# A change to a kernel

A Trainium2 kernel in Tile. Each change is traced through the code before it is run; then its result is given, and at the end why.

## The inputs

From the reference program:

~~~python
D_MODEL = 2048
BATCH = 1
SEQ = 256
DEPTH = 2
CONV_DIM = D_MODEL // 2
CONV_WIDTH = 31
NSA_HEADS = 16
NSA_HEAD_DIM = 64
NSA_KV_HEADS = 4
NSA_GROUP = NSA_HEADS // NSA_KV_HEADS
N_BRANCH = 3
CMP_LEN = 32
CMP_STRIDE = 16
CMP_HIDDEN = 2 * NSA_HEAD_DIM
SEL_LEN = 64
SEL_TOPK = 16
WINDOW = 512
Q_BLOCK = 128
FORCE_BONUS = 1e3
NEG_INF = -1e30
POOL_WINDOWS = (2, 4, 8, 16)
POOL_GROUPS = len(POOL_WINDOWS)
POOL_DIM = D_MODEL // POOL_GROUPS
D_FF = 4 * D_MODEL
EPS = 1e-6
Q_COLS = NSA_HEADS * NSA_HEAD_DIM
KV_COLS = NSA_KV_HEADS * NSA_HEAD_DIM
GATE_COLS = NSA_HEADS * N_BRANCH
IN_COLS = 2 * CONV_DIM + Q_COLS + 2 * N_BRANCH * KV_COLS + GATE_COLS
N_EVEN = (DEPTH + 1) // 2
N_ODD = DEPTH // 2
kernel_name = "hybrid_conv_nsa_pool_block"
_drawn_inputs = setup_inputs
def setup_inputs(seed: int = 0) -> dict:
    key = jax.random.key(seed)
    ks = jax.random.split(key, 24)
    nrm = lambda k, shape, s: jax.random.normal(k, shape, jnp.float32) * s
    dh = NSA_HEAD_DIM
    return {
        "x": nrm(ks[0], (BATCH, SEQ, D_MODEL), 1.0),
        "mix_norm": 1.0 + nrm(ks[1], (DEPTH, D_MODEL), 0.02),
        "mlp_norm": 1.0 + nrm(ks[2], (DEPTH, D_MODEL), 0.02),
        "w_mlp_in": nrm(ks[3], (DEPTH, D_MODEL, D_FF), D_MODEL ** -0.5),
        "w_mlp_out": nrm(ks[4], (DEPTH, D_FF, D_MODEL), D_FF ** -0.5),
        "w_in": nrm(ks[5], (N_EVEN, D_MODEL, IN_COLS), D_MODEL ** -0.5),
        "w_out": nrm(ks[6], (N_EVEN, D_MODEL, D_MODEL), D_MODEL ** -0.5),
        "conv_w": nrm(ks[7], (N_EVEN, CONV_WIDTH, CONV_DIM), CONV_WIDTH ** -0.5),
        "conv_b": nrm(ks[8], (N_EVEN, CONV_DIM), 0.01),
        "conv_ln_g": 1.0 + nrm(ks[9], (N_EVEN, CONV_DIM), 0.02),
        "conv_ln_b": nrm(ks[10], (N_EVEN, CONV_DIM), 0.01),
        "cmp_pos_k": nrm(ks[11], (N_EVEN, CMP_LEN, dh), 0.1),
        "cmp_pos_v": nrm(ks[12], (N_EVEN, CMP_LEN, dh), 0.1),
        "cmp_k_w1": nrm(ks[13], (N_EVEN, CMP_LEN * dh, CMP_HIDDEN), (CMP_LEN * dh) ** -0.5),
        "cmp_k_w2": nrm(ks[14], (N_EVEN, CMP_HIDDEN, dh), CMP_HIDDEN ** -0.5),
        "cmp_v_w1": nrm(ks[15], (N_EVEN, CMP_LEN * dh, CMP_HIDDEN), (CMP_LEN * dh) ** -0.5),
        "cmp_v_w2": nrm(ks[16], (N_EVEN, CMP_HIDDEN, dh), CMP_HIDDEN ** -0.5),
        "pool_w": nrm(ks[17], (N_ODD, POOL_GROUPS, POOL_DIM, POOL_DIM), POOL_DIM ** -0.5),
        "pool_scale": 1.0 + nrm(ks[18], (N_ODD, D_MODEL), 0.02),
        "final_norm": 1.0 + nrm(ks[19], (D_MODEL,), 0.02),
    }
def setup_inputs(seed=0):
    import zlib
    import numpy as np
    out = dict(_drawn_inputs(seed))
    spreads = {}
    factors = {'mix_norm': 3.814,
     'conv_b': 20.045,
     'conv_ln_g': 22.73,
     'conv_ln_b': 52.198,
     'cmp_pos_k': 8.0,
     'pool_scale': 17.466,
     'final_norm': 8.496,
     'mlp_norm': 7.187,
     'cmp_pos_v': 7.582}
    for name, (base, spread) in spreads.items():
        noise = np.random.default_rng([zlib.crc32(name.encode()), seed]).standard_normal(out[name].shape)
        drawn = base * np.exp(spread * noise) if base else spread * noise
        out[name] = __import__('jax').numpy.asarray(drawn.astype(out[name].dtype))
    for name, factor in factors.items():
        out[name] = (out[name] * factor).astype(out[name].dtype)
    return out
~~~

## The kernel

This version passes the check below. Parts that the changes do not touch are left out, as marked.

~~~python
from contextlib import ExitStack
import numpy as np
import concourse.bass as bass
import concourse.tile as tile
from concourse import mybir
from concourse._compat import with_exitstack
F32 = mybir.dt.float32
F32R = mybir.dt.float32r
AF = mybir.ActivationFunctionType
ALU = mybir.AluOpType
AX = mybir.AxisListType.X
PSUM = bass.MemoryType.PSUM
P = 128
S = 256
D = 2048
FF = 8192
KT = D // P
CONV = 1024
CW = 31
HEADS = 16
DH = 64
NCMP = 15
EPS = 1e-6
NEG = -1e30
AHEAD_DMA = 2
AHEAD_SPLIT = 2
RAW_BUFS = 3
PLAIN = 3
WARM = 4
RHO, SLACK = 0.9, 2.0
W_BUFS = 3
LAST_TAP = (1, 0)
DENSE = 8
O_ORDER = ((0, 0), (1, 0), (0, 1), (1, 1), (2, 0), (2, 1), (3, 0), (3, 1))
V_MIX0, V_MIX1, V_MLP0, V_MLP1, V_CB, V_LNG, V_LNB, V_PK, V_PV, V_PS, V_GF = 0, 16, 32, 48, 64, 72, 80, 88, 104, 120, 136
POOL_W = (2, 4, 8, 16)
class Meter:
    def __init__(self, engine):
        self.engine, self.t = engine, 0.0
    def __getattr__(self, name):
        fn = getattr(self.engine, name)
        def call(*args, **kw):
            n = max(int(np.prod(x.shape[1:])) for x in args if hasattr(x, "shape"))
            self.t += 0.06 + n / 960 + (0.06 if name == "scalar_tensor_tensor" else 0)
            return fn(*args, **kw)
        return call
class Weights:
    def __init__(self, nc, vector, pool, src, n):
        self.vector = vector
        self.nc, self.pool, self.src, self.n = nc, pool, src, n
        self.raw, self.parts = {}, {}
        self.loaded = self.split = self.used = 0
        self.done, self.cut, self.lead, self.work, self.hold = 0.0, 2, 0, self.pieces(), True
    def load(self, pieces=1):
        t = self.pool.tile([P, D], F32, tag="raw", bufs=RAW_BUFS, name="wraw")
        n = D // pieces
        for i in range(pieces):
            self.nc.sync.dma_start(t[:, i * n:(i + 1) * n], self.src[self.loaded, :, i * n:(i + 1) * n])
            yield
        self.raw[self.loaded] = t
        self.loaded += 1
    def load_to(self, k):
        while self.loaded <= min(k, self.n - 1):
            for _ in self.load():
                pass
    def pieces(self):
        nc = self.nc
        while self.split < self.n:
            if self.split >= PLAIN:
                raw = self.raw.pop(self.split)
                hi = self.pool.tile([P, D], F32R, tag="whi", bufs=W_BUFS, name="whi")
                lo = self.pool.tile([P, D], F32R, tag="wlo", bufs=W_BUFS, name="wlo")
                self.parts[self.split] = (hi, lo)
                cut = self.cut
                for h in range(cut):
                    c = slice(h * (D // cut), (h + 1) * (D // cut))
                    nc.scalar.activation(hi[:, c], raw[:, c], AF.Copy)
                    self.done = (h + 0.5) / cut
                    yield
                    self.vector.tensor_sub(lo[:, c], raw[:, c], hi[:, c].bitcast(F32))
                    self.done = (h + 1) / cut
                    if h < cut - 1:
                        yield
            self.split += 1
            self.done = 0.0
            yield
    def advance(self, k):
        while not self.hold and self.split < self.n and self.split + self.done < k:
            next(self.work)
    def quarter(self, q):
        self.advance(self.used + AHEAD_SPLIT - 1 + (q + 1) / 4)
    def next(self, k=4):
        u = self.used
        self.used += 1
        self.load_to(u + AHEAD_SPLIT + AHEAD_DMA)
        self.advance(u + AHEAD_SPLIT + self.lead)
        parts = (self.raw.pop(u),) if u < PLAIN else self.parts.pop(u)
        return [t.rearrange("p (k f) -> p k f", k=k) for t in parts]
@with_exitstack
def trunk(ctx: ExitStack, tc: tile.TileContext, a: dict, out: bass.AP, dump: dict | None = None):
# ... lines 101 to 103 left out
    const = ctx.enter_context(tc.tile_pool(name="const", bufs=1, side="left"))
    wpool = ctx.enter_context(tc.tile_pool(name="wpool", bufs=1, side="left"))
    act = ctx.enter_context(tc.tile_pool(name="act", bufs=1, side="left"))
    vector = Meter(nc.vector)
    pe = [0.0]
    def mm(out, w, x, **kw):
        n = int(np.prod(x.shape[1:]))
        pe[0] += max(4 * n / 2400, 0.214) if x.dtype == F32 else max(n / 2400 + 0.0025, 0.107)
        nc.tensor.matmul(out, w, x, **kw)
    W = Weights(nc, vector, wpool, a["ws"], a["ws"].shape[0])
    xraw = act.tile([P, KT, S], F32, tag="xr", bufs=1, name="xraw")
    vec = const.tile([P, a["vec"].shape[1]], F32, name="vec")
    nc.scalar.dma_start(vec, a["vec"])
    first = W.load(4)
    for j in range(4):
        nc.sync.dma_start(xraw[:, 4 * j:4 * j + 4], a["xT"][:, 4 * j:4 * j + 4])
        next(first)
    for _ in first:
        pass
    W.load_to(RAW_BUFS - 1)
    ident = const.tile([P, P], F32, name="ident")
    nc.scalar.dma_start(ident, a["ident"])
    identr = const.tile([P, P], F32R, name="identr")
    neg_half = const.tile([P, 2], F32, name="neg_half")
    vector.memset(neg_half, -0.5)
    onesm = const.tile([P, P], F32, name="onesm")
    vector.memset(onesm, 1.0 / CONV)
    def rms(ss, scale=1.0 / D):
        ms = const.tile([P, 2], F32, tag="ms", bufs=2, name="ms")
        vector.tensor_scalar(ms, ss, scale, EPS, op0=ALU.mult, op1=ALU.add)
        r = const.tile([P, 2], F32, tag="r", bufs=2, name="r")
        nc.gpsimd.tensor_tensor(r, ms, neg_half, op=ALU.pow)
        return r
    def transpose(out, src):
        n = src.shape[0]
        pe[0] += 0.218
        nc.tensor.transpose(out, src, ident[0:n, 0:n])
    def split_evac(hi, lo, src):
        nc.scalar.activation(hi, src, AF.Copy)
        vector.tensor_sub(lo, src, hi.bitcast(F32))
    xT = [None] * 4
    x = None
    def split_x_tiles(dts, g0):
        for dt in dts:
            if dt % 4 == 0:
                xT[dt // 4] = act.tile([P, 4, 512], F32R, tag="xT", bufs=4, name="xT")
            nc.scalar.activation(xT[dt // 4][:, dt % 4, 0:256], x[:, dt], AF.Copy, scale=vec[:, g0 + dt:g0 + dt + 1])
        for dt in dts:
            t = xT[dt // 4][:, dt % 4]
            vector.scalar_tensor_tensor(t[:, 256:512], x[:, dt], vec[:, g0 + dt:g0 + dt + 1], t[:, 0:256].bitcast(F32),
                                        op0=ALU.mult, op1=ALU.subtract)
    with ExitStack() as mx:
        mix = mx.enter_context(tc.tile_pool(name="mix", bufs=1, side="right", reuse_waits="tile"))
        ps1 = mx.enter_context(ExitStack())
        ps = ps1.enter_context(tc.tile_pool(name="ps1", bufs=1, space=PSUM, reuse_waits="tile"))
        def acc1(n=256, dt=F32):
            return ps.tile([P, 512], dt, tag="acc", bufs=8, name="acc")[:, 0:n]
        zeros = mix.tile([P, 512], F32, tag="p", bufs=3, name="zeros")
        vector.memset(zeros, 0.0)
        for _ in range(WARM):
            mm(acc1(512), onesm, zeros, start=True, stop=True)
        def token_sum(src, out):
            for tok in range(2):
                mm(out[:, tok:tok + 1], src[:, tok * P:(tok + 1) * P], onesm[:, 0:1], start=(tok == 0), stop=True,
                   skip_group_check=True)
        def to_rows(src, t, out):
            for tok in range(2):
                transpose(t[:, tok * P:(tok + 1) * P], src[:, tok:tok + 1].to_broadcast([P, P]))
            nc.scalar.activation(out, t, AF.Copy)
        x32 = [mix.tile([P, 8, S], F32, tag="q8", bufs=2, name="x32") for _ in range(2)]
        sqt = mix.tile([P, 2, 4, S], F32, tag="e8", bufs=1, name="sq", padded_shape=[P, 2, 5, S])
        sq = [sqt[:, i] for i in range(2)]
        for j in range(4):
            xj = xraw[:, 4 * j:4 * j + 4]
            for dt in range(4 * j, 4 * j + 4):
                nc.scalar.activation(x32[j // 2][:, dt % 8], xraw[:, dt], AF.Copy,
                                     scale=vec[:, V_MIX0 + dt:V_MIX0 + dt + 1])
            vector.tensor_mul(sq[min(j, 1)], xj, xj)
# ... lines 182 to 186 left out
        r0 = const.tile([P, 2], F32, name="r0")
        rbc = mix.tile([P, S], F32, name="rbc")
        pss = acc1(2)
        def start_steps():
            yield lambda: (token_sum(sq[0][:, 0], pss), vector.tensor_copy(r0, rms(pss, CONV / D)))
            yield lambda: (to_rows(r0, acc1(), rbc), split_x())
        def split_x():
            lo = []
            for j in range(4):
                xn = xraw[:, 4 * j:4 * j + 4]
                vector.tensor_tensor(xn, x32[j // 2][:, 4 * (j % 2):4 * (j % 2) + 4],
                                        rbc[:, None].to_broadcast([P, 4, 256]), op=ALU.mult)
                t = act.tile([P, 4, 512], F32R, tag="xT", bufs=4, name="xT")
                nc.scalar.activation(t[:, :, 0:256], xn, AF.Copy)
                lo.append(lambda t=t, xn=xn: vector.tensor_sub(t[:, :, 256:512], xn, t[:, :, 0:256].bitcast(F32)))
                if j:
                    lo.pop(0)()
                xT[j] = t
            lo.pop(0)()
            W.hold = False
        cw = const.tile([P, 8, CW], F32, name="cw")
        nc.scalar.dma_start(cw, a["cw"])
        conv = None
        steps = [lambda: None] * 4 + list(start_steps())
        def pump(all=False):
            nonlocal conv
            while conv is not None and (all or vector.t < RHO * pe[0] + SLACK):
                what = next(conv, "end")
                if what == "end":
                    conv = None
                elif what == "wait":
                    return
        def beside(q):
            W.quarter(q)
            pump()
            if steps:
                steps.pop(0)()
        ln_steps = []
        def unit_cols(acc):
            w = W.next(16)
            for u in range(4):
                X = xT[u]
                for k in range(4):
                    kk_ = 4 * u + k
                    st, sp = kk_ == 0, kk_ == 15
                    if len(w) == 1:
                        mm(acc, w[0][:, kk_], x32[kk_ // 8][:, kk_ % 8], start=st, stop=sp)
                    else:
                        hi, lo = w
                        mm(acc, hi[:, kk_], X[:, k, 0:256], start=st, stop=False)
                        mm(acc, hi[:, kk_], X[:, k, 256:512], start=False, stop=False)
                        mm(acc, lo[:, kk_], X[:, k, 0:256], start=False, stop=sp)
                beside(u)
        def mm3_toks(acc, X, k, hi, lo, tok, first, last):
            xh, xl = X[:, k, tok * P:(tok + 1) * P], X[:, k, 256 + tok * P:256 + (tok + 1) * P]
            mm(acc, xh, hi, start=first, stop=False)
            mm(acc, xh, lo, start=False, stop=False)
            mm(acc, xl, hi, start=False, stop=last)
        csum = mix.tile([P, S], F32, name="csum")
        def conv_ops():
            for c0 in range(0, 8, 2):
                while c0 + 1 >= conv_ready:
                    yield "wait"
                for j in range(CW):
                    for ct in (c0, c0 + 1):
                        o, w = cacc[:, ct], cw[:, ct, j:j + 1]
                        if j == 0:
                            vector.tensor_scalar(o, cin[:, ct, 0:256], w, vec[:, V_CB + ct:V_CB + ct + 1],
                                                    op0=ALU.mult, op1=ALU.add)
                        else:
                            vector.scalar_tensor_tensor(o, cin[:, ct, j:j + 256], w, o, op0=ALU.mult, op1=ALU.add)
                        yield
                if c0 == 0:
                    vector.tensor_add(csum, cacc[:, 0], cacc[:, 1])
                else:
                    for ct in (c0, c0 + 1):
                        vector.tensor_add(csum, csum, cacc[:, ct])
                        yield
        conv = conv_ops()
        def glu(g, late_g, a, late_a, out):
            sg = mix.tile([P, 256], F32, tag="row", bufs=4, name="sg")
            if late_g:
                vector.tensor_mul(sg, g, rbc)
            nc.scalar.activation(sg, sg if late_g else g, AF.Sigmoid)
            if late_a:
                vector.tensor_mul(sg, sg, rbc)
            vector.tensor_mul(out, a, sg)
        conv_ready = 0
        for ct in range(8):
            g, a_ = acc1(), acc1()
            late = [W.used + i < PLAIN for i in range(2)]
            unit_cols(g)
            unit_cols(a_)
            if ct == 0:
                ctile = act.tile([P, 8 * 286 + 8 * 256], F32, tag="xr", bufs=1, name="ctile")
                cin = ctile[:, 0:8 * 286].rearrange("p (c t) -> p c t", c=8)
                cacc = ctile[:, 8 * 286:].rearrange("p (c t) -> p c t", c=8)
                nc.gpsimd.memset(cin[:, :, 0:30], 0.0)
            glu(g, late[0], a_, late[1], cin[:, ct, 30:286])
            conv_ready = ct + 1
        w1 = []
        for i in range(2):
            t = mix.tile([P, KT, P], F32, tag="q8", bufs=2, name="w1")
            nc.gpsimd.dma_start(t, a["cmp_w1"][i])
            w1.append(t)
        w2 = const.tile([P, 2, P], F32, name="w2")
        nc.gpsimd.dma_start(w2, a["cmp_w2"])
        wgl = []
        for i in range(2):
            t = mix.tile([P, 512], F32, tag="tt", bufs=3, name="wgl")[:, 0:384]
            nc.gpsimd.dma_start(t, a["wgl"][:, i * 384:(i + 1) * 384])
            wgl.append(t.rearrange("p (k f) -> p k f", k=8))
        kk = mix.tile([P, 2, 5, 256], F32, tag="e8", bufs=1, name="kk")
# ... lines 300 to 302 left out
        for pr in range(2):
            for i in range(2):
                acc = acc1()
                unit_cols(acc)
                for s in range(2):
                    src = acc[64 * s:64 * s + 64]
                    nc.scalar.activation(kk[0:64, pr, 2 * i + s], src, AF.Copy)
                    nc.scalar.activation(kk[64:128, pr, 2 * i + s, 0:255], src[:, 1:256], AF.Copy)
        kk2 = mix.tile([P, 2, 2, 2, 256], F32R, name="kk2")
        klo = mix.tile([P, 2, 2, 256], F32R, name="klo")
        v = mix.tile([P, 2, 2, 256], F32, name="v")
        def keys_values(br):
            for i in range(2):
                acc = acc1()
                unit_cols(acc)
                hi = mix.tile([P, 256], F32R, tag="row", bufs=4, name="khi")
                split_evac(hi, klo[:, i, br], acc)
                for h in range(2):
                    for o in range(2):
                        nc.scalar.activation(kk2[64 * o:64 * o + 64, i, h, br], hi[64 * h:64 * h + 64].bitcast(F32), AF.Copy)
            accs = [acc1() for _ in range(2)]
            for u in range(2):
                hi, lo = W.next(8)
                for tok in range(2):
                    for k in range(8):
                        mm3_toks(accs[tok], xT[2 * u + k // 4], k % 4, hi[:, k], lo[:, k], tok,
                                 u == 0 and k == 0, u == 1 and k == 7)
                        if k % 4 == 3:
                            beside(2 * tok + k // 4)
            for tok in range(2):
                nc.scalar.activation(v[:, br, tok], accs[tok], AF.Copy)
        hid = mix.tile([P, 2, 4, 16], F32, name="hid")
        wg = [None]
        def hidden_steps(i):
            pc = []
            def product(k0):
                if k0 == 0:
                    pc.append(acc1(75))
                for k in range(k0, k0 + 4):
                    mm(pc[0], w1[i][:, k], kk[:, i, :, 2 * k:2 * k + 225:16], start=(k == 0), stop=(k == KT - 1))
            def silu():
                pb = const.tile([P, 1], F32, tag="pb", bufs=2, name="pb")
                vector.tensor_copy(pb, pc[0][:, 60:61])
                hz = const.tile([P, 4, 15], F32, tag="hz", bufs=2, name="hz")
                vector.tensor_scalar(hz.rearrange("p g n -> p (g n)"), pc[0][:, 0:60], pb, None, op0=ALU.add)
                hs = const.tile([P, 4, 15], F32, tag="hs", bufs=2, name="hs")
                nc.scalar.activation(hs, hz, AF.Sigmoid)
                nc.gpsimd.memset(hid[:, i, :, 15:16], 0.0)
                vector.tensor_mul(hid[:, i, :, 0:15], hz, hs)
            return [lambda k0=k0: product(k0) for k0 in range(0, KT, 4)] + [silu]
        def split_gates():
            w = mix.tile([P, KT, P], F32R, tag="q8", bufs=2, name="wg")
            wg[0] = w
            for i in range(2):
                k = slice(8 * i, 8 * i + 8)
                nc.scalar.activation(w[:, k, 48:64], wgl[i][:, :, 0:16], AF.Copy, scale=0.0)
                split_evac(w[:, k, 0:48], w[:, k, 64:112], wgl[i])
        kcT = mix.tile([P, 2, 2, 2, 16], F32R, name="kcT")
        vb = mix.tile([P, 4, 4, 64], F32, name="vb")
        def cmp_keys():
            pc = acc1(64)
            mm(pc, w2[:, 0], hid[:, 0].rearrange("p g n -> p (g n)"), start=True, stop=True)
            kc = pc.rearrange("p (m h n) -> p m h n", m=2, h=2)
            nc.scalar.activation(kcT[:, :, :, 0], kc, AF.Copy)
            nc.scalar.activation(kcT[:, :, :, 1], kc, AF.Copy, scale=0.0)
            for half in range(2):
                b = slice(64 * half, 64 * half + 64)
                vector.tensor_sub(kcT[b, :, half, 1], kc[b, :, half], kcT[b, :, half, 0].bitcast(F32))
        hv = mix.tile([P, 4, 4, 32], F32, tag="p", bufs=3, name="hv")
        nc.gpsimd.memset(hv, 0.0)
        nc.gpsimd.memset(vb, 0.0)
        def cmp_vals():
            for r in range(4):
                nc.scalar.activation(hv[:, :, r, 0:16], hid[:, 1], AF.Copy)
        def cmp_vals2():
            pc = acc1()
            for g in range(4):
                mm(pc[:, g * 64:(g + 1) * 64], hv[:, g].rearrange("p r n -> p (r n)"), w2[:, 1, 0:64],
                   start=True, stop=True)
            for r in range(4):
                nc.scalar.activation(vb[32 * r:32 * r + 32, :, r], pc[32 * r:32 * r + 32].rearrange(
                    "p (g d) -> p g d", g=4), AF.Copy)
        nop = lambda: None
        steps += [nop, nop] + hidden_steps(0) + hidden_steps(1) + [split_gates, cmp_keys,
                                                                   cmp_vals, nop, nop, cmp_vals2]
        keys_values(0)
        keys_values(1)
        assert not steps
        gates = mix.tile([P, 2, HEADS, 3], F32, name="gates")
        pg = acc1()[0:112]
        for k in range(KT):
            X, w = xT[k // 4], wg[0][:, k]
            mm(pg, w[:, 0:112], X[:, k % 4, 0:256], start=(k == 0), stop=False, skip_group_check=True)
            mm(pg[0:64], w[:, 0:64], X[:, k % 4, 256:512], start=False, stop=(k == KT - 1), skip_group_check=True)
        gT = mix.tile([P, 256], F32, tag="row", bufs=4, name="gT")
        nc.scalar.activation(gT[0:112], pg, AF.Copy)
        pgt = [None]
        def gates_1():
            pgt = bank("T")[:, 0:224].rearrange("p (t c) -> p t c", t=2)
            for tok in range(2):
                transpose(pgt[:, tok], gT[0:112, tok * P:(tok + 1) * P])
            g = gates.rearrange("p t h b -> p t (h b)")
            nc.scalar.activation(g, pgt[:, :, 64:112], AF.Copy)
            vector.tensor_add(g, g, pgt[:, :, 0:48])
            nc.scalar.activation(g, g, AF.Sigmoid)
        masks = const.tile([P, P + 33], F32, name="masks")
        nc.gpsimd.dma_start(masks, a["masks"])
        cmaskr = const.tile([P, P], F32R, name="cmaskr")
# ... lines 411 to 415 left out
        ps = ps2.enter_context(tc.tile_pool(name="ps2", bufs=1, space=PSUM, reuse_waits="tile"))
        o_tok = mix.tile([P, 2, 1024], F32, tag="e8", bufs=1, name="o_tok")
        qT, Pt, Tt, SM, PV, PC, PP, ab = {}, {}, {}, {}, {}, {}, {}, {}
        def bank(tag, dt=F32):
            return ps.tile([P, 512], dt, tag=tag, bufs=2, name=tag)
        def of_step(s):
            return s // 4, s // 2 % 2, 1 - s % 2
        def scores(s):
# ... lines 424 to 426 left out
            S_ = bank("S")[:, 0:2 * n].rearrange("p (b k) -> p b k", b=2)
# ... lines 428 to 431 left out
            if s % 4 == 0:
                SM[j] = const.tile([P, 2, 2, 2], F32, tag="sums", bufs=4, name="sums")
            nb = const.tile([P, 2], F32, tag="nb", bufs=3, name="nb")
            p = mix.tile([P, 2, n], F32, tag="p", bufs=3, name="p", padded_shape=[P, 2, 256])
            vector.tensor_reduce(nb, S_, axis=AX, op=ALU.max, negate=True)
            def exps():
                for br in range(2):
                    nc.scalar.activation(p[:, br], S_[:, br], AF.Exp, bias=nb[:, br:br + 1],
                                         accum_out=SM[j][:, tok, half, br:br + 1])
                return p
            Pt[s] = exps
        def transpose_p(s):
            n = 2 * (of_step(s)[2] + 1)
            p = Pt.pop(s).rearrange("p b (k q) -> p (b k) q", q=P)
            t = bank("T")
            for i in range(n):
                transpose(t[:, i * P:(i + 1) * P], p[:, i])
            def evac():
                tt = mix.tile([P, n, P], F32, tag="tt", bufs=3, name="tt", padded_shape=[P, 4, P])
                nc.scalar.activation(tt.rearrange("p b q -> p (b q)"), t[:, 0:n * P], AF.Copy)
                return tt
            Tt[s] = evac
        def transposed():
            for s in Tt:
                if callable(Tt[s]):
                    Tt[s] = Tt[s]()
        def values(s):
            j, half, tok = of_step(s)
            g = 2 * (j // 4) + half
            if s % 4 == 0:
                PV[j] = bank("PV").rearrange("p (t h b d) -> p t h b d", t=2, h=2, b=2)
            tt = Tt.pop(s)
            nk = tok + 1
            for br in range(2):
                for kb in range(nk):
                    mm(PV[j][:, tok, half, br], tt[:, br * nk + kb], v[:, br, kb, g * 64:(g + 1) * 64],
                       start=(s % 4 == 0 and br == 0 and kb == 0), stop=(kb == nk - 1), skip_group_check=True)
        def o_view(m, r):
            return o_tok[:, :, m * 512:(m + 1) * 512].rearrange("p t (h r d) -> p t h r d", h=2, r=4)[:, :, :, r]
        def combine(j):
            m, r = divmod(j, 4)
            w = const.tile([P, 2, 2, 2], F32, tag="w", bufs=2, name="w")
            vector.reciprocal(w, SM.pop(j))
            vector.tensor_mul(w, w, gates[:, :, 8 * m + r:8 * m + r + 5:4, 1:3])
            tmp = mix.tile([P, 2, 2, 2, 64], F32, tag="ln", bufs=3, name="cmb")
            vector.tensor_tensor(tmp.rearrange("p t h b d -> p (t h b) d"),
                                    PV.pop(j).rearrange("p t h b d -> p (t h b) d"),
                                    w.rearrange("p t h b -> p (t h b)")[:, :, None].to_broadcast([P, 8, 64]),
                                    op=ALU.mult)
            vector.tensor_add(o_view(m, r), tmp[:, :, :, 0], tmp[:, :, :, 1])
        def step(s):
            def run():
                transposed()
                if 0 <= s - 1 < 32:
                    Pt[s - 1] = Pt[s - 1]()
                if 0 <= s - 2 < 32:
                    transpose_p(s - 2)
                if s < 32:
                    scores(s)
                if 0 <= s - 4 < 32:
                    values(s - 4)
                if s >= 8 and s % 4 == 0:
                    combine((s - 8) // 4)
            return run
        def cmp_scores(j):
# ... lines 497 to 503 left out
            if r == 0:
                PC[m] = mix.tile([P, 2, 2, 4, 16], F32, tag="scm", bufs=1, name="scm")
            lo = const.tile([P, 2, 2, 16], F32, tag="sclo", bufs=2, name="sclo")
# ... lines 507 to 510 left out
        def cmp_exp(m):
            PP[m] = mix.tile([P, 2, 2, 4, 32], F32, tag="pp", bufs=1, name="pp")
            nc.gpsimd.memset(PP[m], 0.0)
            cm = const.tile([P, 16], F32, tag="cm", bufs=2, name="cm")
            s3 = PC[m].rearrange("p t h r n -> p (t h r) n")
            vector.tensor_reduce(cm, s3, axis=AX, op=ALU.max)
            vector.tensor_tensor(s3, s3, cm[:, :, None].to_broadcast([P, 16, 16]), op=ALU.subtract)
            nc.scalar.activation(s3, s3, AF.Exp)
        def cmp_weigh(m):
            s3 = PC[m].rearrange("p t h r n -> p (t h r) n")
            sm = const.tile([P, 2, 2, 4], F32, tag="csm", bufs=2, name="csm")
# ... lines 522 to 532 left out
        def cmp_transpose(m):
            transposed()
            t = bank("T")
            for tok in range(2):
                for half in range(2):
                    i = 2 * tok + half
                    transpose(t[:, i * P:(i + 1) * P], PC[m][:, tok, half].rearrange("p r n -> p (r n)"))
            pcT = mix.tile([P, 2, 2, P], F32, tag="ln", bufs=3, name="pcT")
            nc.scalar.activation(pcT.rearrange("p t g q -> p (t g q)"), t, AF.Copy)
            PC[m] = pcT
        def cmp_values(m):
            transposed()
            for half in range(2):
                g = 2 * m + half
                pv = bank("T")
                for tok in range(2):
                    mm(pv[:, tok * 256:(tok + 1) * 256], PC[m][:, tok, half], vb[:, g].rearrange("p r d -> p (r d)"),
                       start=(tok == 0), stop=True, skip_group_check=True)
                o = o_tok[:, :, g * 256:(g + 1) * 256]
                vector.tensor_add(o, o, pv.rearrange("p (t d) -> p t d", t=2))
        yc = [None, None]
        ln = {}
        def ln_mean():
            transposed()
            pm = bank("T")[:, 0:256]
            mm(pm, onesm, csum, start=True, stop=True)
            ln["mean"] = mix.tile([P, 256], F32, tag="row", bufs=4, name="mean")
            nc.scalar.activation(ln["mean"], pm, AF.Copy)
        def pair(i):
            return cacc[:, 2 * i:2 * i + 2]
        def ln_center(i):
            vector.tensor_tensor(pair(i), pair(i), ln["mean"][:, None].to_broadcast([P, 2, 256]), op=ALU.subtract)
        def ln_square(i):
            ln[i] = mix.tile([P, 2, 256], F32, tag="ln", bufs=3, name="sq")
            nc.scalar.activation(ln[i], pair(i), AF.Square)
        def ln_add(i):
            sq = ln.pop(i)
            if i == 0:
                vector.tensor_add(csum, sq[:, 0], sq[:, 1])
            else:
                for k in range(2):
                    vector.tensor_add(csum, csum, sq[:, k])
        def ln_var():
            transposed()
            pv = bank("T")[:, 0:2]
            token_sum(csum, pv)
            ln["rstd"] = rms(pv, 1.0)
        def ln_rows():
            transposed()
            out = mix.tile([P, 256], F32, tag="row", bufs=4, name="rstd")
            to_rows(ln["rstd"], bank("T")[:, 0:256], out)
            ln["rstd"] = out
        def ln_scale(i):
            for ct in (2 * i, 2 * i + 1):
                vector.scalar_tensor_tensor(cacc[:, ct], cacc[:, ct], vec[:, V_LNG + ct:V_LNG + ct + 1],
                                               ln["rstd"], op0=ALU.mult, op1=ALU.mult)
        def bias(ct):
            return vec[:, V_LNB + ct:V_LNB + ct + 1]
        def ln_sigmoid(i):
            ln[i] = mix.tile([P, 2, 256], F32, tag="ln", bufs=3, name="lsg")
            for k in range(2):
                ct = 2 * i + k
                nc.scalar.activation(ln[i][:, k], cacc[:, ct], AF.Sigmoid, bias=bias(ct))
        def ln_swish(i):
            sg = ln.pop(i)
            for k in range(2):
                ct = 2 * i + k
                vector.scalar_tensor_tensor(cacc[:, ct], cacc[:, ct], bias(ct), sg[:, k], op0=ALU.add, op1=ALU.mult)
        def y_part(i, h):
            if i % 2 == 0 and yc[i // 2] is None:
                yc[i // 2] = mix.tile([P, 4, 512], F32R, tag="q8", bufs=2, name="yc")
            return yc[i // 2][:, 2 * (i % 2):2 * (i % 2) + 2, 256 * h:256 * h + 256]
        def ln_hi(i):
            nc.scalar.activation(y_part(i, 0), pair(i), AF.Copy)
        def ln_lo(i):
            vector.tensor_sub(y_part(i, 1), pair(i), y_part(i, 0).bitcast(F32))
        def pipelined(*stages):
            return [both(*[one(f, t - k) for k, f in enumerate(stages) if 0 <= t - k < 4])
                    for t in range(3 + len(stages))]
# ... lines 612 to 616 left out
        def o_transposed(m, b):
            if not yo:
                yo.extend(act.tile([P, 4, 512], F32R, tag="xT", bufs=4, name="yo") for _ in range(2))
            transposed()
            tp = bank("T")
            for d2 in range(2):
                dt = 4 * m + 2 * b + d2
                for tok in range(2):
                    transpose(tp[:, d2 * 256 + tok * P:d2 * 256 + (tok + 1) * P], o_tok[:, tok, dt * P:(dt + 1) * P])
            split_evac(yo[m][:, 2 * b:2 * b + 2, 0:256], yo[m][:, 2 * b:2 * b + 2, 256:512],
                       tp.rearrange("p (d t) -> p d t", d=2))
        W.cut = 4
        steps += [gates_1]
        for j in range(8):
# ... lines 631 to 633 left out
            qT[j] = mix.tile([P, 2, 256], F32R, tag="q", bufs=2, name="q")
# ... lines 635 to 663 left out
        def load_x(i, n, tag, bufs):
            t = (act if tag == "xT" else mix).tile([P, n, S], F32, tag=tag, bufs=bufs, name="xt",
                                                   padded_shape=[P, 8, S])
            nc.sync.dma_start(t, a["xT"][:, 4 * i:4 * i + n])
            for q in range(n // 4):
                xt[i + q] = t[:, 4 * q:4 * q + 4]
        load_x(0, 8, "xT", 4)
        load_x(2, 4, "xT", 4)
        def o_half():
            if ln_steps and conv is None:
                ln_steps.pop(0)()
            for _ in range(2 if len(steps) > DENSE else 1):
                if steps:
                    steps.pop(0)()
            pump()
        def out_unit(acc, Y, u, between, done):
            hi, lo = W.next()
            order = [(k, i) for k in range(4) for i in range(2)] if u == 0 else [(k, i) for i in range(2) for k in range(4)]
            for n, (k, i) in enumerate(order):
                X = Y[:, k]
# ... lines 684 to 694 left out
        accs = {}
        for dc, u in O_ORDER:
# ... lines 697 to 701 left out
            if u == 1 and dc == 0:
                while steps:
                    steps.pop(0)()
                o_transposed(1, 0)
                o_transposed(1, 1)
                load_x(3, 4, "e8", 1)
            def add(i):
                d = xt[dc][:, 2 * i:2 * i + 2]
                vector.tensor_add(d, d, accs[dc][i])
            out_unit(accs[dc], yo[u], u, o_half, add)
            if (dc, u) == LAST_TAP:
                pump(all=True)
        while len(ln_steps) > 2:
            ln_steps.pop(0)()
        if "cacc" in dump:
            nc.sync.dma_start(dump["cacc"], cacc)
        if "o_tok" in dump:
            nc.sync.dma_start(dump["o_tok"], o_tok)
        ps2.close()
        ps = ctx.enter_context(tc.tile_pool(name="ps3", bufs=1, space=PSUM, reuse_waits="tile"))
        def bank3():
            return ps.tile([P, 512], F32, tag="acc", bufs=8, name="acc")
        x = act.tile([P, KT, S], F32, tag="xr", bufs=1, name="x")
        for dc, u in O_ORDER:
            if u == 0:
                accs[dc] = [bank3().rearrange("p (f t) -> p f t", f=2) for _ in range(2)]
            def finish(i):
                dt = 4 * dc + 2 * i
                vector.tensor_add(x[:, dt:dt + 2], xt[dc][:, 2 * i:2 * i + 2], accs[dc][i])
                split_x_tiles((dt, dt + 1), V_MLP0)
            out_unit(accs[dc], yc[u], u, lambda: ln_steps and ln_steps.pop(0)(), finish)
        if "x1" in dump:
            nc.sync.dma_start(dump["x1"], x)
    W.lead, W.cut = 1, 2
    mlp = ctx.enter_context(tc.tile_pool(name="mlp", bufs=1, side="right", reuse_waits="tile"))
    def add_squares(dt, ssq, add=True):
        if dt == 0:
            nc.scalar.activation(ssq, x[:, dt], AF.Square)
        else:
            j = mlp.tile([P, 256], F32, tag="sq", bufs=2, name="sq")
            nc.scalar.activation(j, x[:, dt], AF.Square)
            if add:
                vector.tensor_add(ssq, ssq, j)
            return j
    def ssq_tile():
        return mlp.tile([P, 256], F32, tag="ssq", bufs=2, name="ssq")
    def unit_wide(acc, X):
        hi, lo = W.next(16)
        for k in range(16):
            Xk = X[k // 4][:, k % 4]
            if k < 15:
                mm(acc, hi[:, k], Xk, start=(k == 0), stop=False)
            mm(acc[:, 0:256], lo[:, k], Xk[:, 0:256], start=False, stop=False)
        mm(acc, hi[:, 15], Xk, start=False, stop=True)
    def both_halves(acc):
        b = mlp.tile([P, 256], F32, tag="b", bufs=3, name="b")
        nc.scalar.activation(b, acc[:, 256:512], AF.Copy)
        t = mlp.tile([P, 256], F32, tag="t", bufs=3, name="t")
        vector.tensor_add(t, acc[:, 0:256], b)
        return t
    def hidden(acc, h):
        t = both_halves(acc)
        vector.scalar_tensor_tensor(t, t, 0.0, t, op0=ALU.max, op1=ALU.mult)
        split_evac(h[:, 0:256], h[:, 256:512], t)
    def h_tile():
        return mlp.tile([P, 4, 512], F32R, tag="h", bufs=5, name="h")
    def first_hidden(out):
        accs = [bank3() for _ in range(4)]
        for u in range(4):
            hi, lo = W.next()
            for ft in range(4):
                f = slice(ft * P, (ft + 1) * P)
                for k in range(4):
                    X = xT[u][:, k]
                    last = u == 3 and k == 3
                    if not last:
                        mm(accs[ft], hi[:, k, f], X, start=(u == 0 and k == 0), stop=False)
                    mm(accs[ft][:, 0:256], lo[:, k, f], X[:, 0:256], start=False, stop=False)
                    if last:
                        mm(accs[ft], hi[:, k, f], X, start=False, stop=True)
                if last:
                    hidden(accs[ft], out[:, ft])
            yield
    def run_mlp(after, first=None):
        ssq = ssq_tile()
        r2 = mlp.tile([P, 256], F32, tag="r2", bufs=2, name="r2")
        for c in range(4):
            hT = []
            for ft in range(16):
                if ft % 4 == 0:
                    hT.append(h_tile())
                if c == 0 and ft < 4:
                    if ft == 0:
                        for _ in first_hidden(hT[0]) if first is None else first(hT):
                            pass
                    continue
                acc = bank3()
                unit_wide(acc, xT)
                hidden(acc, hT[-1][:, ft % 4])
                if c == 0 and 4 <= ft < 12:
                    add_squares(2 * ft - 8, ssq)
                    add_squares(2 * ft - 7, ssq)
                if c == 0 and ft == 14:
                    pr = bank3()[:, 0:256]
                    mm(pr, onesm, ssq, start=True, stop=True)
                    vector.tensor_scalar(r2, pr, CONV / D, EPS, op0=ALU.mult, op1=ALU.add)
                    vector.reciprocal(r2, r2)
            for dt in range(16):
                acc = bank3()
                if c == 3 and dt == 15:
                    hi, lo = W.next(16)
                    acc = acc[:, 0:256]
                    for k in range(16):
                        X = hT[k // 4][:, k % 4]
                        mm(acc, hi[:, k], X[:, 0:256], start=(k == 0), stop=False)
                        mm(acc, hi[:, k], X[:, 256:512], start=False, stop=False)
                        mm(acc, lo[:, k], X[:, 0:256], start=False, stop=(k == 15))
                    t = mlp.tile([P, 256], F32, tag="t", bufs=3, name="t")
                    vector.tensor_mul(t, acc, r2)
                else:
                    unit_wide(acc, hT)
                    t = both_halves(acc)
                    vector.tensor_mul(t, t, r2)
                vector.tensor_add(x[:, dt], x[:, dt], t)
                if c == 3:
                    after(dt)
    def factor(parts):
        pss = bank3()[:, 0:2]
        for i, ssq in enumerate(parts):
            for tok in range(2):
                mm(pss[:, tok:tok + 1], ssq[:, tok * P:(tok + 1) * P], onesm[:, 0:1], start=(i == 0 and tok == 0),
                   stop=True, skip_group_check=True)
        return rms(pss, CONV / D)
    pm = mlp.tile([P, 2, 4, 256], F32R, name="pm")
    for i in range(2):
        pmf = mlp.tile([P, 4, 256], F32, tag="z", bufs=4, name="pmf")
        nc.scalar.dma_start(pmf.rearrange("p g t -> p (g t)"), a["pm"][:, i * 1024:(i + 1) * 1024])
        nc.scalar.activation(pm[:, i], pmf, AF.Copy)
    first_cols = mlp.tile([P, 4, 15], F32, name="first_cols")
    nc.scalar.dma_start(first_cols.rearrange("p g t -> p (g t)"), a["first_cols"].to_broadcast([P, 60]))
    psw = mlp.tile([P, KT], F32, name="psw")
    for gi in range(4):
        vector.tensor_scalar(psw[:, 4 * gi:4 * gi + 4], vec[:, V_PS + 4 * gi:V_PS + 4 * gi + 4],
                                1.0 / POOL_W[gi], None, op0=ALU.mult)
    ssq1 = ssq_tile()
    def after0(dt):
        split_x_tiles((dt,), V_MIX1)
        add_squares(dt, ssq1)
    run_mlp(after0)
    if "x2" in dump:
        nc.sync.dma_start(dump["x2"], x)
    def pool_project(gi):
        hi, lo = W.next()
        acc = [bank3() for _ in range(2)]
        X = xT[gi]
        for k in range(4):
            for tok in range(2):
                xh, xl = (X[:, k, i * 256 + tok * P:i * 256 + (tok + 1) * P] for i in range(2))
                mm(acc[tok], xh, hi[:, k], start=(k == 0), stop=False)
                mm(acc[tok], xh, lo[:, k], start=False, stop=False)
                mm(acc[tok], xl, hi[:, k], start=False, stop=(k == 3))
        return acc
    def pool_split(acc):
        z = [mlp.tile([P, 2, 512], F32R, tag="z", bufs=4, name="z") for _ in range(2)]
        for tok in range(2):
            nc.scalar.activation(z[tok][:, 0], acc[tok], AF.Copy, scale=r1[:, tok:tok + 1])
        for tok in range(2):
            vector.scalar_tensor_tensor(z[tok][:, 1], acc[tok], r1[:, tok:tok + 1], z[tok][:, 0].bitcast(F32),
                                        op0=ALU.mult, op1=ALU.subtract)
        return z
    def pool_mean(gi, z):
        acc = [bank3().rearrange("p (f t) -> p f t", f=2) for _ in range(2)]
        for ft in range(4):
            o, f = acc[ft // 2][:, ft % 2], slice(ft * P, (ft + 1) * P)
            for i in range(2):
                mm(o, z[0][:, i, f], pm[:, 0, gi], start=(ft % 2 == 0 and i == 0), stop=False, skip_group_check=True)
                mm(o[:, P:256], z[1][:, i, f], pm[:, 1, gi, P:256], start=False, stop=(i == 1), skip_group_check=True)
        for i in range(2):
            o = acc[i][:, :, 0:15]
# ... lines 881 to 886 left out
    def pool_and_first(hT):
        pool_mean(1, z1)
        units = first_hidden(hT[0])
        z2 = pool_split(proj2)
        next(units)
        pool_mean(2, z2)
        z3 = pool_split(proj3)
        next(units)
        pool_mean(3, z3)
        yield from units
# ... lines 897 to 905 left out
    def last(dt):
        sq = add_squares(dt, ssq2, dt < 15)
        if dt == 15:
            sums.append(factor([ssq2, sq]))
        nc.scalar.activation(x[:, dt], x[:, dt], AF.Copy, scale=vec[:, V_GF + dt:V_GF + dt + 1])
    run_mlp(last, pool_and_first)
    row = bank3()[:, 0:256]
    for tok in range(2):
        transpose(row[:, tok * P:(tok + 1) * P], sums[0][:, tok:tok + 1].to_broadcast([P, P]))
    rs = mlp.tile([P, 256], F32, tag="t", bufs=3, name="rs")
    nc.scalar.activation(rs, row, AF.Copy)
    d0 = 0
    for n in (4, 4, 4, 2, 2):
        d = x[:, d0:d0 + n]
        vector.tensor_tensor(d, d, rs[:, None].to_broadcast([P, n, 256]), op=ALU.mult)
        nc.sync.dma_start(out[:, d0:d0 + n], d)
        d0 += n
def _units(w, k, f):
    K, F = w.shape
    u = w.reshape(K // (k * P), k, P, F // f, f).transpose(3, 0, 2, 1, 4)
    return u.reshape(-1, P, k * f)
def _layout(i):
    f = np.float32
    n = {k: np.asarray(v) for k, v in i.items()}
    w_in, w_out = n["w_in"][0], n["w_out"][0]
    col = lambda c0, m=512: w_in[:, c0:c0 + m]
    q = w_in[:, 2048:3072].reshape(D, 2, 2, 4, 64).transpose(0, 1, 3, 2, 4).reshape(D, 1024)
    glu = [_units(col(c, 1024), 16, P) for c in (1024, 0)]
    parts = [np.stack(glu, 1).reshape(-1, P, D), _units(col(3072), 16, P)]
    for c in (3584, 4096):
        parts += [_units(col(c, 256), 16, P), _units(col(c + 256, 256), 8, 256)]
# ... lines 937 to 940 left out
    def mlp(l):
        for c in range(4):
            fs = slice(c * 2048, (c + 1) * 2048)
            w1 = n["w_mlp_in"][l][:, fs]
            if c == 0:
                yield _units(w1[:, :512], 4, 512)
                w1 = w1[:, 512:]
            yield _units(w1, 16, P)
            yield _units(n["w_mlp_out"][l][fs], 16, P)
    parts += list(mlp(0))
    parts += [_units(n["pool_w"][0][g], 4, 512) for g in range(4)]
    parts += list(mlp(1))
    rows = [n["mix_norm"], n["mlp_norm"], n["conv_b"], n["conv_ln_g"], n["conv_ln_b"], n["cmp_pos_k"], n["cmp_pos_v"],
            n["pool_scale"], n["final_norm"]]
# ... lines 955 to 961 left out
    valid = ok.any(1)[:P, None]
    pm = np.zeros((S, 4, S))
    cnt = np.minimum(t[None] + 1, np.array(POOL_W)[:, None])
    for g, w in enumerate(POOL_W):
        back = t[None, :] - t[:, None]
        pm[:, g] = ((back >= 0) & (back < w)) - (back == 0) * cnt[g][None]
    pm = pm.reshape(2, P, 4, S).transpose(1, 0, 2, 3).reshape(P, 2048)
    first_cols = (np.array(POOL_W)[:, None] / cnt[:, :15]).reshape(1, 60)
    c = np.ascontiguousarray
    return {
        "xT": c(n["x"][0].T.reshape(KT, P, S).transpose(1, 0, 2)),
        "ws": np.concatenate(parts),
        "wgl": c(w_in[:, 4608:].reshape(KT, P, 48).transpose(1, 0, 2).reshape(P, KT * 48)),
        "cmp_w1": c(w1), "cmp_w2": c(w2), "vec": c(vec),
        "cw": c(n["conv_w"][0].reshape(CW, 8, P).transpose(2, 1, 0)),
        "ident": np.eye(P, dtype=f), "masks": np.concatenate([cm, madd, valid], 1).astype(f), "pm": pm.astype(f),
        "first_cols": first_cols.astype(f),
    }
def kernel(**inputs):
    import concourse.bacc as bacc
    from concourse.bass_utils import run_bass_kernel_spmd
    arrays = _layout(inputs)
    nc = bacc.Bacc("TRN2", target_bir_lowering=False, num_devices=1)
    aps = {k: nc.dram_tensor(f"in_{k}", v.shape, mybir.dt.from_np(v.dtype), kind="ExternalInput").ap()
           for k, v in arrays.items()}
    out = nc.dram_tensor("out", (P, KT, S), F32, kind="ExternalOutput").ap()
    with tile.TileContext(nc) as tc:
        trunk(tc, aps, out)
    r = run_bass_kernel_spmd(nc, [{f"in_{k}": v for k, v in arrays.items()}], core_ids=[0])
    return r.results[0]["out"].transpose(2, 1, 0).reshape(1, S, D)
~~~

## The check

Each version is built for the chip and then run in the instruction-level simulator with its race detector on. The run must end, and the outputs must be finite and agree with the reference within bounds. A version can fail by a data race, a semaphore race, a deadlock, NaN or inf, wrong values, a read of memory that it has not written, or a refusal by the build. The simulator fills memory that was never written with NaN and refuses most reads of bytes that still belong to an earlier tile. Tile gives a tile its slot at its first write; tiles of one tag take their slots in the order in which the code first writes them, while other ready work may be reordered; a deadlock over slots is found when the kernel is built.

## Change 1, to the kernel above

~~~diff
--- before.py
+++ after.py
@@ -25,8 +25,8 @@
 AHEAD_DMA = 2
 AHEAD_SPLIT = 2
 RAW_BUFS = 3
-PLAIN = 3
-WARM = 4
+PLAIN = 4
+WARM = 3
 RHO, SLACK = 0.9, 2.0
 W_BUFS = 3
 LAST_TAP = (1, 0)
@@ -53,12 +53,12 @@
         self.done, self.cut, self.lead, self.work, self.hold = 0.0, 2, 0, self.pieces(), True
     def load(self, pieces=1):
         t = self.pool.tile([P, D], F32, tag="raw", bufs=RAW_BUFS, name="wraw")
-        n = D // pieces
+        u, n = self.loaded, D // pieces
+        self.raw[u] = t
+        self.loaded += 1
         for i in range(pieces):
-            self.nc.sync.dma_start(t[:, i * n:(i + 1) * n], self.src[self.loaded, :, i * n:(i + 1) * n])
+            self.nc.sync.dma_start(t[:, i * n:(i + 1) * n], self.src[u, :, i * n:(i + 1) * n])
             yield
-        self.raw[self.loaded] = t
-        self.loaded += 1
     def load_to(self, k):
         while self.loaded <= min(k, self.n - 1):
             for _ in self.load():
@@ -114,18 +114,20 @@
     xraw = act.tile([P, KT, S], F32, tag="xr", bufs=1, name="xraw")
     vec = const.tile([P, a["vec"].shape[1]], F32, name="vec")
     nc.scalar.dma_start(vec, a["vec"])
-    first = W.load(4)
+    first = [W.load(4), W.load(4)]
     for j in range(4):
         nc.sync.dma_start(xraw[:, 4 * j:4 * j + 4], a["xT"][:, 4 * j:4 * j + 4])
-        next(first)
-    for _ in first:
-        pass
+        for f in first:
+            next(f)
+    for f in first:
+        next(f, None)
     W.load_to(RAW_BUFS - 1)
     ident = const.tile([P, P], F32, name="ident")
     nc.scalar.dma_start(ident, a["ident"])
     identr = const.tile([P, P], F32R, name="identr")
     neg_half = const.tile([P, 2], F32, name="neg_half")
     vector.memset(neg_half, -0.5)
+    nc.scalar.activation(const.tile([P, 2], F32, name="table"), neg_half, AF.Square)
     onesm = const.tile([P, P], F32, name="onesm")
     vector.memset(onesm, 1.0 / CONV)
     def rms(ss, scale=1.0 / D):
@@ -207,7 +209,7 @@
         cw = const.tile([P, 8, CW], F32, name="cw")
         nc.scalar.dma_start(cw, a["cw"])
         conv = None
-        steps = [lambda: None] * 4 + list(start_steps())
+        steps = [lambda: None] * 3 + list(start_steps())
         def pump(all=False):
             nonlocal conv
             while conv is not None and (all or vector.t < RHO * pe[0] + SLACK):
@@ -222,20 +224,21 @@
             if steps:
                 steps.pop(0)()
         ln_steps = []
-        def unit_cols(acc):
-            w = W.next(16)
+        def unit_cols(*accs):
+            ws = [W.next(16) for _ in accs]
             for u in range(4):
                 X = xT[u]
-                for k in range(4):
-                    kk_ = 4 * u + k
-                    st, sp = kk_ == 0, kk_ == 15
-                    if len(w) == 1:
-                        mm(acc, w[0][:, kk_], x32[kk_ // 8][:, kk_ % 8], start=st, stop=sp)
-                    else:
-                        hi, lo = w
-                        mm(acc, hi[:, kk_], X[:, k, 0:256], start=st, stop=False)
-                        mm(acc, hi[:, kk_], X[:, k, 256:512], start=False, stop=False)
-                        mm(acc, lo[:, kk_], X[:, k, 0:256], start=False, stop=sp)
+                for acc, w in zip(accs, ws):
+                    for k in range(4):
+                        kk_ = 4 * u + k
+                        st, sp = kk_ == 0, kk_ == 15
+                        if len(w) == 1:
+                            mm(acc, w[0][:, kk_], x32[kk_ // 8][:, kk_ % 8], start=st, stop=sp)
+                        else:
+                            hi, lo = w
+                            mm(acc, hi[:, kk_], X[:, k, 0:256], start=st, stop=False)
+                            mm(acc, hi[:, kk_], X[:, k, 256:512], start=False, stop=False)
+                            mm(acc, lo[:, kk_], X[:, k, 0:256], start=False, stop=sp)
                 beside(u)
         def mm3_toks(acc, X, k, hi, lo, tok, first, last):
             xh, xl = X[:, k, tok * P:(tok + 1) * P], X[:, k, 256 + tok * P:256 + (tok + 1) * P]
@@ -272,16 +275,19 @@
                 vector.tensor_mul(sg, sg, rbc)
             vector.tensor_mul(out, a, sg)
         conv_ready = 0
-        for ct in range(8):
+        g0, a0 = acc1(), acc1()
+        unit_cols(g0, a0)
+        for ct in range(1, 8):
             g, a_ = acc1(), acc1()
             late = [W.used + i < PLAIN for i in range(2)]
             unit_cols(g)
-            unit_cols(a_)
-            if ct == 0:
+            if ct == 1:
                 ctile = act.tile([P, 8 * 286 + 8 * 256], F32, tag="xr", bufs=1, name="ctile")
                 cin = ctile[:, 0:8 * 286].rearrange("p (c t) -> p c t", c=8)
                 cacc = ctile[:, 8 * 286:].rearrange("p (c t) -> p c t", c=8)
                 nc.gpsimd.memset(cin[:, :, 0:30], 0.0)
+                glu(g0, True, a0, True, cin[:, 0, 30:286])
+            unit_cols(a_)
             glu(g, late[0], a_, late[1], cin[:, ct, 30:286])
             conv_ready = ct + 1
         w1 = []
@@ -833,10 +839,11 @@
                    stop=True, skip_group_check=True)
         return rms(pss, CONV / D)
     pm = mlp.tile([P, 2, 4, 256], F32R, name="pm")
-    for i in range(2):
+    def load_pm(i):
         pmf = mlp.tile([P, 4, 256], F32, tag="z", bufs=4, name="pmf")
         nc.scalar.dma_start(pmf.rearrange("p g t -> p (g t)"), a["pm"][:, i * 1024:(i + 1) * 1024])
-        nc.scalar.activation(pm[:, i], pmf, AF.Copy)
+        return lambda: nc.scalar.activation(pm[:, i], pmf, AF.Copy)
+    pm_parts = [load_pm(i) for i in range(2)]
     first_cols = mlp.tile([P, 4, 15], F32, name="first_cols")
     nc.scalar.dma_start(first_cols.rearrange("p g t -> p (g t)"), a["first_cols"].to_broadcast([P, 60]))
     psw = mlp.tile([P, KT], F32, name="psw")
@@ -847,6 +854,8 @@
     def after0(dt):
         split_x_tiles((dt,), V_MIX1)
         add_squares(dt, ssq1)
+        if pm_parts:
+            pm_parts.pop()()
     run_mlp(after0)
     if "x2" in dump:
         nc.sync.dma_start(dump["x2"], x)
@@ -915,7 +924,7 @@
     rs = mlp.tile([P, 256], F32, tag="t", bufs=3, name="rs")
     nc.scalar.activation(rs, row, AF.Copy)
     d0 = 0
-    for n in (4, 4, 4, 2, 2):
+    for n in (1, 2, 3, 4, 4, 2):
         d = x[:, d0:d0 + n]
         vector.tensor_tensor(d, d, rs[:, None].to_broadcast([P, n, 256]), op=ALU.mult)
         nc.sync.dma_start(out[:, d0:d0 + n], d)
~~~

### Trace

1. Hunks in the diff's order.
- Constants: `PLAIN` 3→4, `WARM` 4→3. These touch tag "raw" (3 slots), the `late` flags and PSUM tag "acc" (8 banks).
- `Weights.load`: `self.raw[u] = t` and `self.loaded += 1` move ahead of the DMAs.
- Opening loads: two generators `W.load(4)` are interleaved with the four `xraw` DMAs.
- New `const` tile "table" `[P, 2]`, written by a Square of `neg_half`.
- `steps` starts with 3 empty entries instead of 4.
- `unit_cols(*accs)`: several accumulators share one pass over u.
- Conv loop: ct 0 is pulled out as `unit_cols(g0, a0)`; `ctile` (tag "xr") and `glu(g0, ...)` move between the two units of ct 1.
- `pm`: DMAs are issued in `load_pm`; the copies are deferred to `after0`; tag "z", 4 slots.
- Output chunks become `(1, 2, 3, 4, 4, 2)`.

2. `load` and its counters. The first `next(f)` on generator 0 takes u=0 and sets loaded=1; on generator 1 it takes u=1 and sets loaded=2. Each j issues one quarter of each unit at n=512, columns `i * n:(i + 1) * n`, from `self.src[u]`. After j=3 all four pieces of both are issued, and `next(f, None)` ends each generator. Would a shared `self.loaded` index mix the sources? No: the DMA line uses the local `u`. `W.load_to(2)` then loads unit 2, so the three raw slots hold 0, 1, 2. In `load_to`, loaded rises by exactly one per exhausted generator, so that loop ends.

3. Four plain units with three raw slots: can this deadlock? In `unit_cols(g0, a0)` the first `W.next` has u=0 and `load_to(4)` emits loads 3 and 4; the second has u=1 and `load_to(5)` emits load 5. Load 3 waits for the release of raw 0, load 4 for raw 1, load 5 for raw 2. Raw 0 and 1 are read by fp32 matmuls of this call, which need only `x32`, not any later load. Raw 2 is read in `unit_cols(g)` of ct 1. Load 6, emitted there, waits for the first of raw 3, 4 and 5 to be released; raw 3 is read in `unit_cols(a_)`. Unit 3 arrives after raw 0 is free. The sync queue's order 3, 4, 5 matches the order of the releases, and no release depends on a later load.

4. Splitting with `PLAIN = 4`. `hold` is True until `split_x` ends, so the first call splits nothing. At ct 1, unit g: used=3; `beside(0)` runs `W.quarter(0)` still held, then `split_x`, which sets `W.hold = False`. `beside(1)` asks `advance(3 + 2 - 1 + 0.5)` = 4.5: `pieces` steps over 0 to 3, pops raw 4 (in the dict since load 4 was emitted), and does half of it. Does `pieces` ever pop a plain unit that `next` wants? `if self.split >= PLAIN` and `u < PLAIN` use the same constant, so unit 3 is popped only by `next`. `beside(3)` gives 5.0. At u=3, `next` emits load 7, which waits for the next raw slot; raw 4 is already split. In a_, used=4, quarters reach 6.0: unit 5 is split. At ct 2, u=4, `advance(6)` is already met and `parts.pop(4)` exists. During u=4, `quarter(3)` reaches 7.0, so units 4, 5, 6 are held in the three "whi"/"wlo" slots. That is a fit; units 4 and on are freed by their matmuls.

5. `steps`. The list has 3 empty entries plus 2. The first call has four `beside` calls: empty, empty, empty, `token_sum` and `rms`. The fifth `beside` (ct 1, g, u=0) runs `to_rows` and `split_x`. In `unit_cols`, `X = xT[u]` may be None in the first call and at ct 1 u=0, but `len(w) == 1` there, so X is not used. Unit 4, the first split unit, comes after all four `xT` tiles are written. `steps` is empty long before the later `steps +=`, so `assert not steps` sees its former count.

6. Interleaved accumulation. g0 and a0 are two "acc" tiles, one bank each. Per accumulator, `kk_` still runs 0 to 15, `start` at 0 and `stop` at 15. The Trainium skill's page on PSUM says `first_mm` clears the bits of the written bank only, so a0's start leaves g0's bits alone. First-write order in "acc": three warm tiles, g0, a0, pss, g1, the row tile; that is 8. a1 takes a bank from a warm tile, whose only access is its matmul. The lines around 182 to 186 are left out and could use a bank too; no printed line holds a bank against that order.

7. Does `ctile` overwrite `xraw` too early? Both use "xr", one slot. The last accesses of `xraw` are `split_x`'s multiplies, Copies and the closures in `lo`; the final `lo.pop(0)()` runs inside `split_x`, in the fifth `beside`. The memset of `cin[:, :, 0:30]` comes after all of `unit_cols(g)`. The release of `xraw` therefore depends only on earlier work. A reader of `xraw` after that is absent: plain unit 3 reads `x32`, whose "q8" slots are next written by `w1` after the conv loop.

8. Values in `glu`. For ct 0 the call passes True, True: both were computed from `x32` without the norm, and `rbc` is written in `to_rows` before. For ct 1, `late` is taken with used=2: 2<4 and 3<4, both True; unit 3 is plain, as required. At ct 2 used=4 gives False, False. The stack in the printed part of `_layout`, `np.stack(glu, 1)`, alternates g and a, which suits the order g0, a0, g1, a1. `glu` writes `cin[:, 0, 30:286]` before `conv_ready` becomes 2; `conv_ops` waits while `1 >= conv_ready`, so neither column 0 nor 1 is read early. `conv_ready = 0` is set before the first `beside`, so the closure has a value when `pump` asks.

9. "table". `neg_half` is memset by VectorE first and Tile orders the Square behind it. The output has 8 bytes per partition, is never read, and occupies its own name in `const`. ScalarE writing fp32 SBUF is legal. The growth is small.

10. `pm`. `load_pm(i)` binds its own `pmf` and `i`. Two of four "z" slots are held through `run_mlp(after0)`. Does anything need those slots before the release? The next "z" writers are in `pool_split`, used in the pool stage after `run_mlp(after0)`. `after` is called for dt 0 to 15 at c=3; dt 0 pops the i=1 copy, dt 1 the i=0 copy. Both halves of `pm` are thus written before `pool_mean` reads them. The order of the two copies does not matter, as they fill different halves.

11. Output. 1+2+3+4+4+2 = 16: starts 0, 1, 3, 6, 10, 14, all in `x[:, 0:16]`. Every tile is scaled once and stored once.

12. Pace. `pe[0]` and `vector.t` shift slightly, changing how many conv taps `pump` emits per call. Completion is still forced by `pump(all=True)` at `LAST_TAP`, and the printed consumer `o_half` tests `conv is None`.

13. Weighing. No printed line gives a fault. The riskiest new access is the earlier-written slot "xr" by `ctile` between g and a_ of ct 1, closed by the last `lo.pop(0)()` in `split_x` at the fifth `beside`. Next is the fourth plain unit over three raw slots, closed by the release order of step 3. What remains is a small doubt over the omitted lines. The forecast is a pass.

Verdict before the run: it passes the check (chance of passing: 90 in 100).

### Result

The version passed the check.

## Why change 1 passed

A near version deadlocked:

~~~text
DeadlockException: Deadlock detected!
Tile ctile_190 (needed by I-191, InstMemset from kernel.py::290) is waiting for a slot of tag 'xr' of pool 'act' (bufs=1); all of that tag's slots are held by xraw_66.
Tile wraw_243 (needed by I-244, InstDMACopy from kernel.py::60) is waiting for a slot of tag 'raw' of pool 'wpool' (bufs=3); all of that tag's slots are held by wraw_147, wraw_149, wraw_199.
If the tiles on a line above must be live at the same time, raise bufs= for their tag or give some of them another tag.
  line 997, in kernel: with tile.TileContext(nc) as tc:
~~~

From that version to this one:

~~~diff
--- before.py
+++ after.py
@@ -276,17 +276,17 @@
             vector.tensor_mul(out, a, sg)
         conv_ready = 0
-        for ct in range(8):
+        g0, a0 = acc1(), acc1()
+        unit_cols(g0, a0)
+        for ct in range(1, 8):
             g, a_ = acc1(), acc1()
             late = [W.used + i < PLAIN for i in range(2)]
-            if ct == 0:
-                unit_cols(g, a_)
-            else:
-                unit_cols(g)
-                unit_cols(a_)
-            if ct == 0:
+            unit_cols(g)
+            if ct == 1:
                 ctile = act.tile([P, 8 * 286 + 8 * 256], F32, tag="xr", bufs=1, name="ctile")
                 cin = ctile[:, 0:8 * 286].rearrange("p (c t) -> p c t", c=8)
                 cacc = ctile[:, 8 * 286:].rearrange("p (c t) -> p c t", c=8)
                 nc.gpsimd.memset(cin[:, :, 0:30], 0.0)
+                glu(g0, True, a0, True, cin[:, 0, 30:286])
+            unit_cols(a_)
             glu(g, late[0], a_, late[1], cin[:, ct, 30:286])
             conv_ready = ct + 1
~~~

It holds because `split_x` is emitted before `ctile` claims the one slot of tag "xr". `xraw` owns that slot and `split_x` is its last printed user. `steps` has three empty entries, then `token_sum`, then `to_rows` with `split_x`, so `split_x` runs in the fifth `beside`. The merged `unit_cols(g0, a0)` makes only four. `unit_cols(g)` of ct 1 makes the fifth, and only then come the `memset` of `cin` and `glu(g0, True, a0, True, cin[:, 0, 30:286])`. `rbc` is also written by then.

The near version called `unit_cols(g, a_)` at ct 0 and then created `ctile`, after four `beside` calls. The message shows the result: `ctile_190`, needed by InstMemset I-191, waits for 'xr', held by `xraw_66`. Likely, `glu`'s write into `cin` sits on VectorE ahead of `split_x`'s multiplies; `xraw` is released only after these and `split_x`'s Copies and subtractions. In that version `glu` also read `rbc` before `to_rows` wrote it, which the same lines repair. The second wait, `wraw_243` behind three held raw slots, is likely the consequence: the weight splits that free them come after `split_x` clears `W.hold`. The message names the slots, not that instruction cycle. That a tile waits for its tag's slot comes from the message; it decides only where, as likely here, the instructions that free the slot are held behind a write that needs it; the count of `beside` calls comes from the code.

The original kernel ran two calls, eight `beside`, before `ctile`, with `split_x` in the sixth.

On a chip. No chip run of this version is shown, and a pass in the simulator leaves that open.

The trace in hindsight. The forecast was right. Step 7 decided it, with the count of step 5: `split_x` falls in the fifth `beside` and the `memset` of `cin` follows all of `unit_cols(g)`. The near version's message confirms that this slot was the place at risk. Step 8's point that `rbc` is written before `glu` uses it belongs to the same order. Step 3's raw-slot release order also holds here.

The doubt in step 6 about left-out lines taking a PSUM bank is settled for the simulator by the pass.

To carry over. When units are merged so that a queue of deferred steps is popped fewer times, count the pops before a new tile takes a single-slot tag, and check that the step holding the old tile's last accesses is already emitted.
